# A change to a kernel

A Trainium2 kernel in Tile. Each change is traced through the code before it is run; then its result is given, and at the end why.

## The inputs

From the reference program:

~~~python
D_MODEL = 1024
BATCH = 1
SEQ = 256
DEPTH = 2
N_A_LAYERS = DEPTH // 2
N_B_LAYERS = DEPTH - N_A_LAYERS
POOL_WINDOWS = (2, 4, 8, 16)
N_POOL_GROUPS = len(POOL_WINDOWS)
POOL_GROUP = D_MODEL // N_POOL_GROUPS
HEAD_DIM = 64
N_HEADS = D_MODEL // HEAD_DIM
MOBA_BLOCK = 256
MOBA_TOPK = 3
Q_BLOCK = 128
NUM_BUCKETS = 32
MAX_DISTANCE = 128
D_FF = -(-8 * D_MODEL // (3 * 256)) * 256
EPS = 1e-6
DEPTH_2 = 1
CTX_LEN = 256
GRID_W = 64
HG_HEADS = 4
HG_DK = 128
HG_DV = 128
HG_KEY_WIDTH = HG_HEADS * HG_DK
HG_WIDTH = HG_HEADS * HG_DV
HG_CHUNK = 16
CM_CHUNK = 128
CM_GROUPS = 4
CM_WIDTH = 512
CM_GROUP_DIM = CM_WIDTH // CM_GROUPS
ROWS_PER_CHUNK = CM_CHUNK // GRID_W
SPLIT_IDX = (HG_KEY_WIDTH, 2 * HG_KEY_WIDTH, 3 * HG_KEY_WIDTH, 3 * HG_KEY_WIDTH + HG_WIDTH,
             3 * HG_KEY_WIDTH + 2 * HG_WIDTH, 3 * HG_KEY_WIDTH + 2 * HG_WIDTH + 2 * CM_WIDTH)
D_IN = 3 * HG_KEY_WIDTH + 2 * HG_WIDTH + 2 * CM_WIDTH + 2 * D_MODEL
N_EXPERTS = 64
TOP_K = 8
def setup_inputs(seed=0):
    out = dict(first_inputs(seed))
    for name, value in second_inputs(seed + 1).items():
        if name != "x":
            out[name + "_2"] = value
    return out
def setup_inputs(seed=0):
    import zlib
    import numpy as np
    out = dict(_drawn_inputs(seed))
    spreads = {}
    factors = {'ctx_2': 4.952,
     'c_ctx_2': 5.013,
     'g_post_ffn_2': 4.032,
     'lb_logits_2': 6.733,
     'g_hgrn_out_2': 2.775,
     'cm_ln_b_2': 5.651}
    for name, (base, spread) in spreads.items():
        noise = np.random.default_rng([zlib.crc32(name.encode()), seed]).standard_normal(out[name].shape)
        drawn = base * np.exp(spread * noise) if base else spread * noise
        out[name] = jnp.asarray(drawn.astype(out[name].dtype))
    for name, factor in factors.items():
        out[name] = (out[name] * factor).astype(out[name].dtype)
    return out
~~~

## The kernel

This version passes the check below. Parts that the changes do not touch are left out, as marked.

~~~python
from contextlib import ExitStack
import numpy as np
import concourse.bass as bass
import concourse.tile as tile
from concourse import mybir
from concourse.bass import ds
F32 = mybir.dt.float32
F32R = mybir.dt.float32r
BF = mybir.dt.bfloat16
I32 = mybir.dt.int32
AF = mybir.ActivationFunctionType
ALU = mybir.AluOpType
AX = mybir.AxisListType
# ... lines 14 to 16 left out
D = 1024
T = 256
NF = 22
TAIL = 2
EPS = 1e-6
BIG = 1.0e30
N_EX = 64
# ... lines 24 to 30 stand in the diff
NUNIT = len(UNITS)
def column_plan():
    count = {k: UNITS.count(k) * ROOM[k][0] for k in "HMS"}
    assert sum(count.values()) == N_EX - NFIX and 2 * UNITS[:NFIX // 2].count("F") == NFIX
    at = {"H": 0, "M": count["H"], "S": count["H"] + count["M"]}
    cols, first = [], []
    for k in UNITS[NFIX // 2:]:
        first.append(len(cols))
        for _ in range(ROOM[k][0]):
            cols.extend((at[k], s) for s in range(0, ROOM[k][1], 64))
            at[k] += 1
    return cols, first, count["H"], count["H"] + count["M"]
# ... lines 43 to 47 left out
def weight_plan():
    plan = []
    def ffn(l):
        for fb in range(NF):
            plan.extend([("gate", l, fb), ("up", l, fb)])
            if 0 <= fb - 1 < NF - TAIL:
                plan.append(("down", l, fb - 1))
            if l == 1 and fb in CTX_AT:
                plan.append(CTX_UNITS[CTX_AT.index(fb)])
        plan.extend(("down", l, f) for f in range(NF - TAIL, NF))
# ... lines 58 to 62 left out
    for n, k in (("ff", 4), ("fb", 4), ("hq", 4), ("hi", 4), ("cv", 4), ("cu", 4), ("hg", 4), ("ga", 8), ("gb", 8)):
        plan.extend((n, b) for b in range(k))
    for b in range(4):
        plan.extend([("wa", b), ("wb", b)])
    plan.extend(("out", b) for b in range(8))
    return plan
PLAN = weight_plan()
# ... lines 70 to 76 stand in the diff
F0_SPLITS = (None, None, 0)
POOL_SPLITS = (0, None, 1)
O_SPLITS = (None, None, 0)
O_TAIL = 2
AH2 = 1
FIRST = (3, 3)
# ... lines 83 to 88 left out
LO_PARTS = "vvvvvvvvvvvvvvvgvgvgvgvgvgvgvgvgvgvgvgvgvgvgvgvgvgvgvvvvvvvv"
# ... lines 90 to 92 left out
class Stream:
# ... lines 94 to 104 left out
    def splits(self, upto):
        nc = self.K.nc
        while self.ns <= min(upto, len(PLAN) - 1):
# ... lines 108 to 113 left out
            eng = self.lo or (nc.vector if late < 0 or LO_PARTS[late] == "v" else nc.gpsimd)
            eng.tensor_tensor(l, t, h, op=ALU.subtract)
            self.split[self.ns] = (h, l)
            self.ns += 1
    def get(self, spec, ahead=None):
        assert PLAN[self.nu] == spec, (PLAN[self.nu], spec)
        self.splits(self.nu + (self.ahead if ahead is None else ahead))
# ... lines 121 to 123 left out
class Kern:
    def __init__(self, tc, A, dbg=None):
        self.tc, self.nc, self.A, self.dbg = tc, tc.nc, A, dbg
    def dump(self, name, ap):
        if self.dbg is not None and name in self.dbg:
            self.nc.sync.dma_start(out=self.A["dbg_" + name], in_=ap)
    def psw(self, shape=(128, 512)):
        return self.ps.tile(list(shape), F32, tag="w", bufs=2, name="pw")
    def pst(self, shape=(128, 512)):
        return self.ps.tile(list(shape), F32, tag="t", bufs=2, name="pt")
    def psa(self, shape=(128, 512)):
        return self.ps.tile(list(shape), F32, tag="acc", bufs=4, name="pa")
    def small(self, shape, tag, bufs, dt=F32):
        return self.per.tile(list(shape), dt, tag=tag, bufs=bufs, name=tag)
    def row(self, src, at, n, queue=None):
# ... lines 139 to 152 left out
    def new_ss(self):
        return [self.small([128, 2], "ss", 8) for _ in range(2)]
    def share(self, ss, n):
        self.nc.vector.tensor_scalar(ss[:, 0:1], ss[:, 0:1], 1.0 / n, EPS, op0=ALU.mult, op1=ALU.add)
    def rstd(self, ss, n, shared=False):
        if not shared:
            self.share(ss, n)
        return self.root(ss[:, 1:2], ss[:, 0:1], n)
    def root(self, v, b, n):
# ... lines 162 to 164 left out
        nc.vector.reciprocal(r, r)
        return r
    def newton_rsqrt(self, v, y, t):
        V, P = self.nc.vector, self.nc.gpsimd
        V.tensor_scalar(t.bitcast(I32), v.bitcast(I32), 1, None, op0=ALU.logical_shift_right)
        V.tensor_scalar(y.bitcast(I32), t.bitcast(I32), -1, 0x5F3759DF, op0=ALU.mult, op1=ALU.add)
        for _ in range(3):
# ... lines 172 to 175 left out
    def scaled(self, src, r, g, h, sh=None, eng=None):
        nc = self.nc
        sl = slice(512 * h, 512 * h + 512)
        hx = self.small([128, 512], "hx", 3)
        nc.vector.scalar_tensor_tensor(hx, src[:, sl], r, g[:, sl], op0=ALU.mult, op1=ALU.mult)
        if sh is not None:
            (eng or nc.vector).tensor_tensor(hx, hx, sh[:, sl], op=ALU.add)
# ... lines 183 to 190 left out
    def t4_parts(self, pt, c, h, dst):
# ... lines 192 to 194 left out
        self.nc.vector.tensor_tensor(lo[o], pt, hi[o], op=ALU.subtract)
    def fm(self, out, w, act, nk=8, off=0):
        wh, wl = w
        ah, al = act
        for p, (a, b) in enumerate(((wh, ah), (wl, ah), (wh, al))):
# ... lines 200 to 203 left out
    def tm(self, out, act, k, c, w, lo, n, first, last):
        wh, wl = w
        ah, al = act
        cs = slice(128 * c, 128 * c + 128)
        for p, (a, b) in enumerate(((ah, wh), (ah, wl), (al, wh))):
            self.nc.tensor.matmul(out, a[:, k, cs], b[:, lo:lo + n], start=(first and p == 0), stop=(last and p == 2))
    def rows_product(self, nm, act, n_units, tail=TAIL):
        acc = [[self.psa() for _ in range(2)] for _ in range(2)]
        head, at, ws = n_units - tail, [0], {}
# ... lines 213 to 229 left out
    def boundary(self, rest, res, sums, root, half, hT, fills, ahead=1):
        self.ws.lo = self.nc.gpsimd
# ... lines 232 to 234 left out
        def parts(c, h):
            self.t4_parts(pt[c, h], c, h, hT)
# ... lines 237 to 268 left out
        self.ws.lo = None
        self.late = [lambda r=r: self.ada_post(*r) for r in late if r is not None]
    def boundary_early(self, rest, res, sums, root, half, hT, fills, splits):
# ... lines 272 to 278 left out
        self.ws.lo = self.nc.gpsimd
# ... lines 280 to 287 left out
        ps, posts = {}, []
        def fill(nb, h):
            if h == 0:
                ps[nb] = self.psa()
            post = self.ada_half(nb, ps[nb], h)
            if h == 1:
                posts.append(lambda: self.ada_post(*post))
# ... lines 295 to 310 left out
        self.ws.lo = None
# ... lines 312 to 329 left out
    def run(self):
        tc, nc, A = self.tc, self.nc, self.A
        with ExitStack() as ctx:
            ctx.enter_context(tc.manual_schedule())
            self.per = per = ctx.enter_context(tc.tile_pool(name="per", bufs=1))
            self.ps = ctx.enter_context(tc.tile_pool(name="ps", bufs=1, space=PSUM))
# ... lines 336 to 347 left out
            with ExitStack() as ws_ctx:
# ... lines 349 to 357 left out
                self.ep = ctx.enter_context(tc.tile_pool(name="ep", bufs=1, side="right", reuse_waits="tile"))
# ... lines 359 to 366 left out
        self.sc = self.small([128, 8, 32], "sc", 1)
# ... lines 368 to 371 left out
    def ada_load(self, nb, tile):
        nc, A = self.nc, self.A
        two = lambda src: bass.AP(tensor=src.tensor, offset=src.offset, ap=[[0, 2], [1, 512]])
        at = 32 * (nb % 2)
# ... lines 376 to 391 left out
        ps = psum()
# ... lines 393 to 401 left out
    def ada_post(self, nb, ps, mo, gt):
# ... lines 403 to 406 left out
        if gt is not None:
            nc.vector.scalar_tensor_tensor(mo, mo, 1.0 if kind in (1, 4) else 0.0, gt, op0=ALU.add, op1=ALU.mult)
        at = {0: 1, 1: 0, 2: 4, 3: 5, 4: 6, 5: 7}[kind]
# ... lines 410 to 413 left out
    def lower_bounds(self, p):
# ... lines 415 to 419 left out
        def work():
# ... lines 421 to 423 left out
            nc.vector.tensor_tensor(l0, l0, m, op=ALU.subtract)
            nc.vector.tensor_tensor(l1, l1, m, op=ALU.subtract)
            nc.scalar.activation(l, l, AF.Exp)
            nc.vector.tensor_tensor(m, l0, l1, op=ALU.add)
            nc.vector.reciprocal(m, m)
# ... lines 429 to 450 left out
    def ada_fills(self, *nbs):
        f = [lambda nb=nb: self.ada(nb, self.psa) for nb in nbs]
        return f[:-1], [], f[-1:], []
    def pool_mixer(self, p):
# ... lines 455 to 458 left out
        ps = self.psa()
        for _ in range(NWARM):
            nc.tensor.matmul(ps[:, 0:256], z[:, 0:128], z[:, 0:256], start=True, stop=True)
        hs = [slice(512 * e, 512 * e + 512) for e in range(2)]
        g = self.small([128, 1024], "grow", 3)
        pm = p.tile([128, 4, 384], F32, tag="bias", name="pm")
        def gains(e):
            src = A["norm_mixer"]
            nc.sync.dma_start(out=g[:, hs[e]], in_=bass.AP(tensor=src.tensor, offset=src.offset + 512 * e, ap=[[0, 128], [1, 512]]))
        for c in range(2):
            for sl in hs:
# ... lines 470 to 475 left out
        sc = self.row(A["pool_scale"], 0, 1024, nc.sync)
# ... lines 477 to 485 left out
        def gained(c, e):
            nc.vector.tensor_tensor(h[:, c, hs[e]], x[:, c, hs[e]], g[:, hs[e]], op=ALU.mult)
        r = []
        for c in range(2):
            self.squares(x[:, c, :], ss[c])
            r.append(self.rstd(ss[c], 1024))
# ... lines 492 to 501 left out
        for i in range(4):
            nc.vector.tensor_tensor(pw[:, i], pw[:, i], sc[:, None, 256 * i:256 * i + 256].to_broadcast([128, 2, 256]), op=ALU.mult)
# ... lines 504 to 506 left out
        for b in range(8):
            ps = self.psw([128, 256])
# ... lines 509 to 512 left out
        nc.scalar.activation(self.sc[:, :, 0:2], self.cc, AF.Silu)
        self.warm(AF.Sqrt)
        def rest(c, nb):
            acc = self.psa()
            for gg in range(2):
                grp = 2 * nb + gg
                for cc in range(2):
                    nc.tensor.matmul(acc[:, 256 * gg:256 * gg + 256], dT[:, 2 * grp + cc, 128 * c:128 * c + 128],
                                     pw[:, grp, cc, :], start=(cc == 0), stop=(cc == 1))
# ... lines 522 to 525 left out
        self.dump("x_pool", self.x)
    def ffn(self, l, inside):
# ... lines 528 to 531 left out
        for fb in range(NF):
            ps = self.psw()
# ... lines 534 to 541 left out
            if fb == 1:
                acc.extend([self.psa() for _ in range(2)] for _ in range(2))
            if 0 <= fb - 1 < NF - TAIL:
# ... lines 545 to 550 left out
        self.ws.lo = self.nc.gpsimd
        ws = [self.ws.get(("down", l, f), NF - f + DOWN_AHEAD[l]) for f in range(NF - TAIL, NF)]
        early = ((0, 0), (0, 1), (1, 0))[:FIRST[l]]
        for c, nb in early:
            for f, w in zip(range(NF - TAIL, NF - 1), ws):
                down(f, c, nb, w)
        def rest(c, nb):
            if (c, nb) not in early:
                for f, w in zip(range(NF - TAIL, NF - 1), ws):
                    down(f, c, nb, w)
            down(NF - 1, c, nb, ws[-1])
            return acc[c][nb]
# ... lines 563 to 571 stand in the diff
        nc.scalar.copy(ah[:, 0, :], a)
        nc.gpsimd.tensor_tensor(al[:, 0, :], a, ah[:, 0, :], op=ALU.subtract)
        return ah, al
    def first_ffn(self, p):
        inside = {fb: [] for fb in range(NF)}
        def ada(nb):
            def go():
# ... lines 579 to 591 left out
        inside[1].append(work)
        inside[2].append(store)
        for i, fb in enumerate((6, 9, 12, 15)):
            inside[fb].append(lambda i=i: load_bias(i))
        slots = [0, 1, 3, 4, 7, 10, 13, 14, 16, 17, 18, 19, 20, 21]
        for nb in range(1, 8):
            a, b = slots[2 * nb - 2:2 * nb]
            inside[a].append(load(nb))
            inside[b].append(lambda nb=nb: half[nb]())
            if nb < 6:
                inside[b + 2].append(ada(nb))
        inside[2].append(self.lbt[0])
        inside[3].append(self.lbt[1])
        inside[19].append(rows)
        inside[20].append(rows2)
# ... lines 607 to 610 left out
        self.dump("x_ffn0", self.x)
    def bias_table(self, p):
        nc, A = self.nc, self.A
        oh = p.tile([32, 384], F32, tag="oh", name="oh")
        rb = p.tile([32, 16], F32, tag="rb", name="rb")
        ng = p.tile([16, 384], F32, tag="ng", name="ng")
        nc.gpsimd.dma_start(out=oh, in_=A["bucket"])
# ... lines 618 to 620 left out
        def work():
            ps = self.pst([16, 384])
            nc.tensor.matmul(ps, rb, oh, start=True, stop=True)
# ... lines 624 to 633 left out
    def attention(self, p):
# ... lines 635 to 639 left out
        hq = tuple(p.tile([128, 8, 256], F32R, tag="hq", bufs=2, name="hq") for _ in range(2))
        hx = {}
        for b in range(8):
            ps = self.psw([128, 256])
# ... lines 644 to 652 left out
        qT = [p.tile([128, 8, 256], F32, tag="qT", bufs=2, name="qT") for _ in range(2)]
        nc.gpsimd.memset(qT[0][64:128], 0.0)
        nc.gpsimd.memset(qT[1][0:64], 0.0)
        acc = [[self.psa() for _ in range(2)] for _ in range(2)]
# ... lines 657 to 664 left out
        self.dump("kT", kT)
        self.dump("v", v)
# ... lines 667 to 669 left out
        def queries(b):
            ps = self.psw([128, 256])
# ... lines 672 to 674 left out
        def scores(hp):
            S[hp] = [self.psa([128, 384]) for _ in range(2)]
# ... lines 677 to 680 left out
        def largest(hp):
# ... lines 682 to 688 left out
            for c, sl, n in halves:
                nc.vector.reduce_max(mx[hp][:, c, :], s[hp][:, :, sl], axis=AX.X)
# ... lines 691 to 696 left out
        def divide(hp):
            t, m = s[hp], sm[hp]
            nc.vector.reciprocal(m, m)
            for c, sl, n in halves:
                nc.vector.tensor_tensor(t[:, :, sl], t[:, :, sl], m[:, c, :, None].to_broadcast([128, 2, n]),
                                        op=ALU.mult)
        def turn(hp):
            pts[hp] = []
            for e in range(2):
                pp = (self.psw, self.pst)[e]([128, 384])
# ... lines 707 to 710 left out
                pts[hp].append(t)
        def values(hp):
# ... lines 713 to 719 left out
            nc.vector.tensor_tensor(oT[1][:, hp, :], po, oT[0][:, hp, :], op=ALU.subtract)
        parts = {"e": exps, "s": scores, "l": largest, "d": divide, "v": values, "t": turn}
        late = {"e": 2, "s": 1, "l": 1, "d": 2, "v": 3, "t": 2}
        step = None
        self.ws.lo = nc.gpsimd
# ... lines 725 to 745 left out
    def second_ffn(self, p):
# ... lines 747 to 807 left out
        for nb, at in ADA_AT:
# ... lines 809 to 828 left out
        def states():
            self.S = self.per.tile([128, 2, 4, 128], F32, tag="acc8", name="S")
            for d in range(2):
                ps = self.psw([128, 4, 128])
                for h in range(4):
                    hs = slice(128 * h, 128 * h + 128)
# ... lines 835 to 880 left out
    def tile8(self, shape, dt=F32):
        return self.ep.tile(list(shape), dt, tag="ex", bufs=NEX, name="ex")
# ... lines 883 to 888 left out
    def mixer(self):
# ... lines 890 to 976 left out
        side = branches()
# ... lines 978 to 1065 left out
    def gelu2(self, z, dst=None):
        nc = self.nc
        t = self.scratch()[:, 0:z.shape[-1]]
        dst = t if dst is None else dst
# ... lines 1070 to 1075 left out
    def hgrn(self, kf, qT, vt, cs):
# ... lines 1077 to 1079 left out
        for _ in range(2):
            t = self.tile8([128, 2, 4, 256])
            nc.gpsimd.memset(t, 0.0)
            kq.append((t[:, 0], t[:, 1]))
        bk = self.tile8([128, 2, 4, 256])
        b, kT = bk[:, 0], bk[:, 1]
        at = self.tile8([128, 2, 4, 256])
# ... lines 1087 to 1092 left out
        for d in range(2):
# ... lines 1094 to 1108 left out
            def near():
                K, Q = pair()
                nc.vector.tensor_tensor(blk(Q, 16), blk(b, 16), blk(b, 16)[:, :, mid:mid + 1].to_broadcast([128, 64, 16]),
                                        op=ALU.subtract)
# ... lines 1113 to 1117 left out
            def level(L):
                v = lambda t: flat(t).rearrange("p (m two l) -> p m two l", two=2, l=L)
                M = 512 // L
                lst = L - 1 if d == 0 else 0
                tot = v(b)[:, :, src, lst:lst + 1].to_broadcast([128, M, L])
                K, Q = pair()
                Ks, Qt = v(K)[:, :, src, :], v(Q)[:, :, tgt, :]
                nc.vector.tensor_tensor(Ks, tot, v(b)[:, :, src, :], op=ALU.subtract)
# ... lines 1126 to 1131 left out
            def prod(KQ, m):
                K, Q = KQ
                for c in range(2):
# ... lines 1135 to 1138 left out
                    nc.vector.copy_predicated(at[:, c, :, sl],
                                              m[:, None, :].to_broadcast([128, 4, 128]).bitcast(I32), ps)
# ... lines 1141 to 1148 left out
            yield
            for i, L in enumerate((16, 32, 64, 128)):
                cur = level(L)
                yield
# ... lines 1153 to 1157 left out
            yield
            across(prev)
            yield
            if po is None:
                po = [self.psa() for _ in range(2)]
            for c in range(2):
                sl = slice(128 * c, 128 * c + 128)
                for h in range(4):
                    hs = slice(128 * h, 128 * h + 128)
                    terms = [(at[:, c, h, sl], vt[:, c, hs]), (e1[:, h, sl], self.S[:, d, h, :])]
                    if c == tgt:
                        terms.append((at[:, src, h, sl], vt[:, src, hs]))
                    for j, (l, r) in enumerate(terms):
                        nc.tensor.matmul(po[c][:, hs], l, r, start=first[c],
                                         stop=(d == 1 and h == 3 and j == len(terms) - 1), skip_group_check=True)
                        first[c] = False
            yield
        return po
    def post(self, ctx, ws_ctx):
        nc, x = self.nc, self.x
        V = nc.vector
# ... lines 1179 to 1181 left out
        yg = self.yg
# ... lines 1183 to 1185 left out
        while step():
            pass
        self.warm(AF.Sqrt)
        self.h2 = h2 = self.per.tile([128, 2, 2, 1024], F32R, tag="h16", name="h2")
# ... lines 1190 to 1192 left out
        self.br, self.tri8 = tmp[:, 0:64], tmp[:, 64:128].rearrange("p (a b) -> p a b", a=8)
        lg = tmp[:, 128:256].rearrange("p (c e) -> p c e", c=2)
        br = self.A["b_router"]
        nc.gpsimd.dma_start(out=self.br, in_=bass.AP(tensor=br.tensor, offset=0, ap=[[0, 128], [1, 64]]))
        nc.gpsimd.dma_start(out=self.tri8, in_=self.A["tri8"])
        self.ei = self.small([64, 4], "ei", 1)
        nc.gpsimd.dma_start(out=self.ei, in_=self.A["eidx"])
        self.at = self.small([128, 128], "lower", 1)
        nc.gpsimd.dma_start(out=self.at, in_=self.A["colat"])
        self.loads(3 + NEX - 4)
        hs = [slice(512 * h, 512 * h + 512) for h in range(2)]
        def gain(c, nb, acc):
            V.tensor_tensor(yg[:, c, hs[nb]], acc, GP1[:, hs[nb]], op=ALU.mult)
        def sums(c, h, r):
            sl = hs[h]
            V.scalar_tensor_tensor(x[:, c, sl], yg[:, c, sl], r, x[:, c, sl], op0=ALU.mult, op1=ALU.add)
        def gains(c, h, eng):
            sl = hs[h]
            eng.tensor_tensor(yg[:, c, sl], x[:, c, sl], G2[:, sl], op=ALU.mult)
        def resid(c, h, r, eng):
            sums(c, h, r)
            gains(c, h, eng)
        def sqx(c, h):
            self.square(x[:, c, hs[h]], sx[c][:, h:h + 1])
# ... lines 1217 to 1226 stand in the diff
                pts[c, h] = self.pst([128, 4, 128])
                for k in range(4):
                    nc.tensor.transpose(pts[c, h][:, k, :], yg[:, c, 512 * h + 128 * k:512 * h + 128 * k + 128], self.ident)
        def copies(c, *eng):
            for h in range(2):
                o = h2T[:, 4 * h:4 * h + 4, 128 * c:128 * c + 128]
                eng[h](o, pts[c, h])
# ... lines 1234 to 1245 left out
        acc.append(first(1, 1))
# ... lines 1247 to 1257 left out
        self.eq = ctx.enter_context(self.tc.tile_pool(name="eq", bufs=1, side="left", reuse_waits="tile"))
        self.ep2 = ctx.enter_context(self.tc.tile_pool(name="ep2", bufs=1, side="left", reuse_waits="tile"))
        self.h2T = h2T = self.eq.tile([128, 8, 256], F32, tag="xg", bufs=1, name="h2T")
        self.loads(3 + NEX - 4 + NEX2)
        self.lg, pl = lg, self.psa([128, 2, 64])
        def logits(c):
            for k in range(8):
                nc.tensor.matmul(pl[:, c, :], h2T[:, k, 128 * c:128 * c + 128], wrt[:, k, :], start=(k == 0), stop=(k == 7))
        def scores(c):
            nc.scalar.activation(lg[:, c, :], pl[:, c, :], AF.Sigmoid)
# ... lines 1268 to 1275 left out
        self.shared = self.shared_products()
        self.fill(GU_AT[0])
        for h in range(2):
            second(1, h, r1)
        flip(1)
        copies(1, nc.scalar.copy, nc.scalar.copy)
        choose = self.choices()
# ... lines 1283 to 1293 stand in the diff
        nc = self.nc
# ... lines 1295 to 1307 stand in the diff
            sg = sel[:, c, :].rearrange("p (g e) -> p g e", e=8)
            for i in range(8):
                V.max(m8[:, c, i, :], sg[:, i, :])
            V.tensor_tensor(gs[:, c, :], m8[:, c, :, 0], m8[:, c, :, 1], op=ALU.add)
            V.max(top[:, c, :], gs[:, c, :])
            V.tensor_copy(g8[:, c, 0:4], top[:, c, 0:4])
            V.match_replace(gn[:, c, :], g8[:, c, :], gs[:, c, :], -3.0e38)
            V.tensor_tensor(gn[:, c, :], gn[:, c, :], gs[:, c, :], op=ALU.is_equal)
            V.copy_predicated(sg, gn[:, c, :, None].to_broadcast([128, 8, 8]).bitcast(I32),
                              self.low[:, :, None].to_broadcast([128, 8, 8]))
# ... lines 1318 to 1327 stand in the diff
        pp = self.pst([128, 2, 64])
# ... lines 1329 to 1357 stand in the diff
        for c in range(2):
            pt = self.pst([128, 2, 128])
            for f in range(2):
                nc.tensor.transpose(pt[:, f, :], act[c][:, 128 * f:128 * f + 128], self.ident)
            aT.append(keep[:, 256 * c:256 * c + 256].rearrange("p (f t) -> p f t", f=2))
            nc.scalar.copy(aT[c], pt)
        self.acc = [[self.psa() for nb in range(2)] for c in range(2)]
        def down(c, nb):
            for f in range(2):
                nc.tensor.matmul(self.acc[c][nb], aT[c][:, f, :], w[2][:, 1024 * f + 512 * nb:1024 * f + 512 * nb + 512],
                                 start=False, stop=(f == 1), skip_group_check=True)
        self.down = down
        yield
    def placement(self):
        nc, M, ei = self.nc, self.M, self.ei
        V = nc.vector
        tmp = _Arena(self.small([128, 512], "hx", 3))
        t = lambda n: tmp.tile([64, n])
        idx, given, key0 = ei[:, 0:1], ei[:, 2:3], ei[:, 3:4]
        ranks, bases = self.at[0:64, 0:NCOL], self.at[0:64, 64:64 + NCOL]
        n = N_EX - NFIX
        pc = self.pst([64, n + 1])
        for c in range(2):
            nc.tensor.matmul(pc[:, 0:n], self.ones[:, 0:64], M[:, c, 0:n], start=(c == 0), stop=(c == 1))
        for c in range(2):
            nc.tensor.matmul(pc[:, n:n + 1], M[:, c, :], self.ones[:, 0:1], start=(c == 0), stop=(c == 1))
        keys, key, rank, cnt = t(n), t(1), t(1), t(1)
        V.scalar_tensor_tensor(keys, pc[:, 0:n], float(N_EX), self.iota[0:64, 0:n], op0=ALU.mult, op1=ALU.subtract)
        V.scalar_tensor_tensor(key, pc[:, n:n + 1], float(N_EX), key0, op0=ALU.mult, op1=ALU.add)
        V.tensor_scalar(keys, keys, key, None, op0=ALU.is_gt)
        V.reduce_sum(rank, keys, axis=AX.X)
        V.tensor_copy(cnt, pc[:, n:n + 1])
        oe, ob = t(NCOL), t(NCOL)
        V.tensor_scalar(oe, ranks, rank, None, op0=ALU.is_equal)
        V.tensor_tensor(ob, oe, bases, op=ALU.mult)
        yield
# ... lines 1394 to 1400 left out
        V.tensor_tensor(less, less, given, op=ALU.mult)
        V.scalar_tensor_tensor(room, room, -64.0, less, op0=ALU.add, op1=ALU.add)
        V.tensor_tensor(cnt, cnt, room, op=ALU.add)
        self.val = self.small([64, 8], "val", 1)
        V.tensor_scalar(self.val[:, 0:4], self.iota[0:64, 0:4], float(CAP), cnt, op0=ALU.mult, op1=ALU.is_lt)
        V.tensor_scalar(room, room, 1000.0, None, op0=ALU.add)
        V.tensor_scalar(self.val[:, 4:8], self.iota[0:64, 0:4], -float(CAP), room, op0=ALU.mult, op1=ALU.add)
        yield
        self.slotp = self.small([128, 2, NCOL], "slotp", 1)
        self.Wp = self.small([128, 2, NCOL], "Wp", 1)
        yield from self.columns(oe, ob, 0.0, self.slotp, self.Wp, tmp.tile([64, 2, 128]))
    def columns(self, oe, ob, off, slots, W, tt):
        nc = self.nc
        for src, dst in ((self.slot, slots), (self.W, W)):
# ... lines 1415 to 1418 left out
            yield
            px = self.pst(dst.shape)
            for c in range(2):
                nc.tensor.matmul(px[:, c, :], tt[:, c, :], oe, start=True, stop=(dst is W))
                if dst is slots:
                    nc.tensor.matmul(px[:, c, :], self.ones[0:64, :], ob, start=False, stop=True)
            if dst is slots:
# ... lines 1426 to 1428 left out
            yield
    def overflow(self):
        nc, ei, val = self.nc, self.ei, self.val
        tmp = _Arena(self.small([128, 512], "hx", 3))
        t = lambda tag, shape: tmp.tile(list(shape))
        ne = t("ne", (64, 1))
        nc.vector.reduce_sum(ne, val[:, 0:4], axis=AX.X)
        yield
        po = self.pst([64, 1])
        nc.tensor.matmul(po, self.upper[0:64, 0:64], ne, start=True, stop=True)
        oh = t("ohl", (64, 4, NLIST))
        rk = t("rkl", (64, 1))
        for b in range(4):
            nc.vector.tensor_scalar(rk, po, float(b), None, op0=ALU.add)
            nc.vector.tensor_scalar(oh[:, b, :], self.iota[0:64, 0:NLIST], rk, val[:, b:b + 1],
                                    op0=ALU.is_equal, op1=ALU.mult)
        yield
        pe = self.pst([1, NLIST + 1])
        for b in range(4):
            nc.tensor.matmul(pe[:, 0:NLIST], ei[:, 0:1], oh[:, b, :], start=(b == 0), stop=(b == 3))
# ... lines 1449 to 1453 left out
        nc.vector.tensor_tensor(oe, oh[:, 0, :], oh[:, 1, :], op=ALU.add)
        nc.vector.tensor_scalar(ob, oh[:, 0, :], val[:, 4:5], None, op0=ALU.mult)
        for b in range(1, 4):
            if b > 1:
                nc.vector.tensor_tensor(oe, oe, oh[:, b, :], op=ALU.add)
            nc.vector.scalar_tensor_tensor(ob, oh[:, b, :], val[:, 4 + b:5 + b], ob, op0=ALU.mult, op1=ALU.add)
        self.slotx = self.small([128, 2, NLIST], "slotx", 1)
        self.Wx = self.small([128, 2, NLIST], "Wx", 1)
        yield from self.columns(oe, ob, -1000.0, self.slotx, self.Wx, t("tt", (64, 2, 128)))
    def load_unit(self, n):
        u = n - NFIX // 2
        if u < 0:
            idx = [N_EX - NFIX + 2 * n + e for e in range(2)]
        else:
            idx = self.entry(self.plan, FIRST_COL[u], ROOM[UNITS[n]][0])
        self.ex[n] = [[] for _ in idx]
        yield from self.load_experts(idx, self.ex[n])
    def load_experts(self, idx, ws):
        src = self.A["ex"]
        for i in range(3):
            for e, x in enumerate(idx):
# ... lines 1475 to 1477 left out
                ws[e].append(w)
                yield 1
    def entry(self, li, lo, n):
        return [self.nc.values_load(li[0:1, lo + j:lo + j + 1] if isinstance(lo, int) else li[0:1, ds(lo + j, 1)],
                                    engines=[ET.SP], min_val=0, max_val=N_EX - 1) for j in range(n)]
    def tiles(self):
        for i in range(3):
            if i == 2:
                for n in range(DOWN_AT):
                    yield from self.load_unit(n)
                self.wsh.append(self.tile_ex())
            self.nc.sync.dma_start(out=self.wsh[i], in_=self.A["exs"][:, 2048 * i:2048 * i + 2048])
            yield 1
        for n in range(DOWN_AT, NUNIT):
            yield from self.load_unit(n)
    def loads(self, upto):
        if self.nload == 0:
            self.feed = self.tiles()
        while self.nload < upto:
            self.nload += 1
            if next(self.feed, 0) == 0:
                break
    def experts(self):
# ... lines 1501 to 1505 left out
        def onehot(units, iota=self.iota):
            oh = self.small([128, 2, 256], "hx", 3, F32R)
            ow = pair[turn[0] % 2]
            turn[0] += 1
            for j, (slot, W) in enumerate(units):
                n = slot.shape[-1]
                shape = [128, 2, n, 128 // n]
# ... lines 1513 to 1520 stand in the diff
            for k0 in range(0, 8, 2):
                ps = self.pst([128, 2, 256])
                for j in range(2):
                    k = k0 + j
                    for i in range(4):
                        nc.tensor.matmul(ps[:, j, 0:m], self.h2[:, i // 2, i % 2, 128 * k:128 * k + 128],
                                         oh[:, i % 2, 0:m],
# ... lines 1528 to 1532 left out
            return xg, ow
        def front(ws, xg, j, inside={}):
            r, o = 128 // len(ws), 128 * j
            gu = self.psw()
            for k in range(8):
                for f in inside.get(k, ()):
                    f()
# ... lines 1540 to 1548 stand in the diff
            r = 128 // len(ws)
            for c, nb in ((0, 0), (0, 1), (1, 0)):
                scatter(c, nb)
            pt = self.pst([128, 2, 128])
            for f in range(2):
                nc.tensor.transpose(pt[:, f, :], act[:, 128 * f:128 * f + 128], self.ident)
            aT = self.small([128, 2, 128], "al", TAIL + 1)
            nc.scalar.copy(aT, pt)
            pt = self.pst([128, 256])
            for c in range(2):
                nc.tensor.transpose(pt[:, 128 * c:128 * c + 128], ow[:, c, 128 * j:128 * j + 128], self.ident)
            scatter(1, 1)
            sw = self.small([128, 1], "sw", 2)
            oT = self.small([128, 2, 128], "ah", TAIL + 1, F32R)
            nc.vector.reduce_sum(sw, pt, axis=AX.X)
# ... lines 1564 to 1566 left out
            for nb in range(2):
                y = self.psw()
                for f in range(2):
                    for e, w in enumerate(ws):
# ... lines 1571 to 1575 left out
                nc.vector.scalar_tensor_tensor(yl[:, sl], y, sw, yh[:, sl], op0=ALU.mult, op1=ALU.subtract)
            return oT, yh, yl
        def scatter(oT, *y, start=False):
            def go(c, nb, parts=(0, 1)):
                sl = slice(512 * nb, 512 * nb + 512)
                for i in parts:
# ... lines 1582 to 1590 left out
        def columns(n, given):
            u = n - NFIX // 2
            if u < 0:
                sl = slice(N_EX - NFIX + 2 * n, N_EX - NFIX + 2 * n + 2)
                return given[:, :, sl], self.W[:, :, sl]
            sl = slice(FIRST_COL[u], (FIRST_COL + [NCOL])[u + 1])
            return self.slotp[:, :, sl], self.Wp[:, :, sl]
        def two(n, given=None):
            return [columns(n + j, self.slot if given is None else given) for j in range(2)]
# ... lines 1600 to 1615 stand in the diff
            if n % 2 == 1 and n + 1 < NUNIT:
                oh = onehot(two(n + 1))
            pend = scatter(*(back(ws, act, grp[1], n % 2, pend) if n else back(ws, act, grp[1], 0)), start=(n == 0))
            next(side, None)
            if n == 0:
                next(side)
            if n == DOWN_AT:
                done += 1
                for c in range(2):
                    for nb in range(2):
                        self.down(c, nb)
                GP2 = self.row(self.rows, 7 * 1024, 1024)
            self.loads(done + NEX + NEX2 + 12)
        all4(pend)
        n = nc.values_load(self.li[0:1, NLIST:NLIST + 1], min_val=0, max_val=NLIST - 1)
        with tc.For_i(0, n, 2) as i:
            ws = [[], []]
            for _ in self.load_experts(self.entry(self.li, i, 2), ws):
                pass
            grp = gather(*onehot([(self.slotx[:, :, ds(i, 2)], self.Wx[:, :, ds(i, 2)])]), 1)
            all4(scatter(*back(ws, front(ws, grp[0], 0), grp[1], 0)))
        self.warm(AF.Sqrt)
        acc, x, ss = self.acc, self.x, self.new_ss()
        o = q.tile([128, 2, 1024], F32, tag="xg", bufs=1, name="fo")
# ... lines 1640 to 1658 left out
class _Arena:
    def __init__(self, t):
        self.t, self.at = t, 0
    def tile(self, shape):
        n = int(np.prod(shape[1:]))
        v = self.t[0:shape[0], self.at:self.at + n]
        self.at += n
        assert self.at <= self.t.shape[-1]
        if len(shape) > 2:
            names = "abcd"[:len(shape) - 1]
            v = v.rearrange("p (%s) -> p %s" % (" ".join(names), " ".join(names)),
                            **{k: int(d) for k, d in zip(names, shape[1:])})
        return v
def _prepare(I):
# ... lines 1673 to 1678 left out
    gu, dn = I["w_gate_up"], I["w_down"]
# ... lines 1680 to 1682 left out
    def unit(s):
        k = s[0]
        if k == "gate":
            return fmblk(gu[s[1]], s[2])
        if k == "up":
            return fmblk(gu[s[1]], NF + s[2])
# ... lines 1689 to 1706 left out
        if k in ("wa", "wb"):
            w = I["w_branch_a_2" if k == "wa" else "w_branch_b_2"][0]
            return np.concatenate([fmblk(w, 2 * s[1]), fmblk(w, 2 * s[1] + 1)], axis=1)
# ... lines 1710 to 1717 left out
    A["ex"] = n2(np.concatenate([
        I["w_expert_gu_2"][0].reshape(N_EX, 8, 128, 512).transpose(0, 2, 1, 3).reshape(N_EX, 128, 4096),
        I["w_expert_down_2"][0].reshape(N_EX, 2, 128, 1024).transpose(0, 2, 1, 3).reshape(N_EX, 128, 2048)], axis=2))
    A["exs"] = n2(np.concatenate([sgu.reshape(8, 128, 512).transpose(1, 0, 2).reshape(128, 4096),
                                  sdn.reshape(2, 128, 1024).transpose(1, 0, 2).reshape(128, 2048)], axis=1))
# ... lines 1723 to 1737 left out
    A["cst"] = n2(np.concatenate([np.eye(128), upper, np.ones((128, 128)), iota, np.full((128, 1), -BIG)], axis=1))
    A["lower"] = n2(upper.T)
    pm = np.zeros((256, 4, 256), np.float64)
    for g, win in enumerate((2, 4, 8, 16)):
# ... lines 1742 to 1745 left out
    A["poolm"] = n2(np.concatenate([pm[0:128], pm[128:256, :, 128:256]], axis=2))
# ... lines 1747 to 1750 left out
    oh = np.zeros((32, 384), f32)
    for m in range(127, 383):
        oh[bucket[m], m] = 1.0
    A["bucket"] = oh
# ... lines 1755 to 1758 left out
    same = lambda L: (ar[:, None] // L) == (ar[None, :] // L)
    s, t = ar[:, None], ar[None, :]
    for d in range(2):
# ... lines 1762 to 1764 left out
        for i, L in enumerate((16, 32, 64)):
            mc[:, 3 + 4 * d + i] = same(2 * L) & ~same(L) & le
    wsp = I["w_spatial_2"][0].transpose(2, 0, 1).reshape(128, 512)
    A["mcst"] = n2(np.concatenate([mc.reshape(128, 1280), wsp, np.broadcast_to(I["g_hgrn_out_2"][0], (128, 128))], axis=1))
    tri8 = np.zeros((128, 8, 8), f32)
    tri8[:] = (np.arange(8)[None, :] < np.arange(8)[:, None])[None]
    A["tri8"] = tri8
    ei = np.ones((64, 4), f32)
    ei[:, 0] = np.arange(64)
    ei[:, 2] = ei[:, 0] < N_EX - NFIX
    ei[:, 3] = -ei[:, 0] - 1.0e6 * (1.0 - ei[:, 2])
    at = np.zeros((128, 128), f32)
    at[:, 0:NCOL] = [r for r, _ in COLS]
    at[:, 64:64 + NCOL] = [-s for _, s in COLS]
    A["colat"] = at
    A["eidx"] = ei
    return A
def kernel(**inputs):
# ... lines 1783 to 1789 stand in the diff
        Kern(tc, A).run()
    r = _run(nc, [arrays], core_ids=[0])
    return r.results[0]["out"].reshape(1, T, D)
~~~

## The check

Each version is built for the chip and then run in the instruction-level simulator with its race detector on. The run must end, and the outputs must be finite and agree with the reference within bounds. A version can fail by a data race, a semaphore race, a deadlock, NaN or inf, wrong values, a read of memory that it has not written, or a refusal by the build. The simulator fills memory that was never written with NaN and refuses most reads of bytes that still belong to an earlier tile. Tile gives a tile its slot at its first write; tiles of one tag take their slots in the order in which the code first writes them, while other ready work may be reordered; a deadlock over slots is found when the kernel is built.

## Change 1, to the kernel above

~~~diff
--- before.py
+++ after.py
@@ -24,7 +24,7 @@
 CAP = 64
 NLIST = 32
 NEX = 11
-NEX2 = 6
+NEX2 = 8
 NFIX = 8
 UNITS = "FFFFSSMHMSMMHMSMMHMSMMMHSMMM"
 ROOM = {"F": (2, 64), "H": (1, 128), "M": (2, 64), "S": (4, 32)}
@@ -70,7 +70,7 @@
 GB_LOADS = (0, 0, 1, 1, 1, 3, 2, 2)
 MERGE_LOADS = (2, 3, 3, 3, 4, 4, 4, 5)
 OUT_LOADS = (5, 5, 6, 6)
-GU_AT = (4, 1, 2, 2)
+GU_AT = (3, 2, 5, 6)
 DOWN_AT = 9
 POOL_FILLS, O_FILLS = ((), ((0, 0),), ((0, 1),)), ((), ((9, 0), (9, 1)), ())
 F0_FILLS = (((6, 0), (6, 1)), ((7, 0), (7, 1)), ())
@@ -563,9 +563,9 @@
         return rest
     def swiglu(self, ps):
         nc = self.nc
-        sil = self.small([128, 256], "sil", 2)
+        sil = self.small([128, 256], "sil", 1)
         nc.scalar.activation(sil, ps[:, 0:256], AF.Silu)
-        a = self.small([128, 256], "a32", 2)
+        a = self.small([128, 256], "a32", 1)
         nc.vector.tensor_tensor(a, sil, ps[:, 256:512], op=ALU.mult)
         ah = self.small([128, 1, 256], "ah", TAIL + 1, F32R)
         al = self.small([128, 1, 256], "al", TAIL + 1, F32R)
@@ -1217,10 +1217,12 @@
         def second(c, h, r):
             sl = hs[h]
             V.scalar_tensor_tensor(yg[:, c, sl], yg[:, c, sl], r, sh2[:, sl], op0=ALU.mult, op1=ALU.add)
-        def parts(c):
+        def high(c):
             for sl in hs:
                 nc.scalar.copy(h2[:, 0, c, sl], yg[:, c, sl])
-                nc.gpsimd.tensor_tensor(h2[:, 1, c, sl], yg[:, c, sl], h2[:, 0, c, sl], op=ALU.subtract)
+        def low(c, h, eng):
+            sl = hs[h]
+            eng.tensor_tensor(h2[:, 1, c, sl], yg[:, c, sl], h2[:, 0, c, sl], op=ALU.subtract)
         pts = {}
         def flip(c):
             for h in range(2):
@@ -1283,11 +1285,15 @@
         choose(0)
         self.fill(GU_AT[1])
         logits(1)
-        parts(0)
+        high(0)
+        for h in range(2):
+            low(0, h, V)
         scores(1)
+        high(1)
+        low(1, 1, nc.gpsimd)
         self.warm(AF.Silu)
-        parts(1)
         choose(1)
+        low(1, 0, V)
         self.fill(GU_AT[2])
         self.dump("xl2", x)
     def choices(self):
@@ -1295,13 +1301,11 @@
         V = nc.vector
         tmp = _Arena(self.small([128, 1024], "grow", 3))
         t3 = lambda shape=(128, 2, 64): tmp.tile(list(shape))
-        br, tri8, lg = self.br, self.tri8, self.lg
+        br, lg = self.br, self.lg
         sel, m8, gs, g8, gn = t3(), t3((128, 2, 8, 8)), t3((128, 2, 8)), t3((128, 2, 8)), t3((128, 2, 8))
-        top, rep, wsum = t3((128, 2, 8)), t3(), t3((128, 2))
+        top, rep, self.wsum = t3((128, 2, 8)), t3(), t3((128, 2))
         self.slot1 = t3()
         self.M = M = self.small([128, 2, 64], "M", 1)
-        ws = self.small([128, 2, 2, 64], "sc", 1)
-        self.W, self.slot = W, _ = ws[:, 0], ws[:, 1]
         V.memset(g8[:, :, 4:8], -3.0e38)
         def go(c):
             V.tensor_tensor(sel[:, c, :], lg[:, c, :], br, op=ALU.add)
@@ -1318,10 +1322,6 @@
             V.max(top[:, c, :], sel[:, c, :])
             V.match_replace(rep[:, c, :], top[:, c, :], sel[:, c, :], -3.0e38)
             V.tensor_tensor(M[:, c, :], rep[:, c, :], sel[:, c, :], op=ALU.not_equal)
-            V.tensor_tensor(W[:, c, :], lg[:, c, :], M[:, c, :], op=ALU.mult)
-            V.reduce_sum(wsum[:, c:c + 1], W[:, c, :], axis=AX.X)
-            V.reciprocal(wsum[:, c:c + 1], wsum[:, c:c + 1])
-            V.tensor_scalar(W[:, c, :], W[:, c, :], wsum[:, c:c + 1], 2.5, op0=ALU.mult, op1=ALU.mult)
         return go
     def route(self):
         nc, M = self.nc, self.M
@@ -1329,29 +1329,36 @@
         nc.tensor.matmul(pp[:, 0, :], self.upper, M[:, 0, :], start=True, stop=True)
         nc.tensor.matmul(pp[:, 1, :], self.ones, M[:, 0, :], start=True, stop=False)
         nc.tensor.matmul(pp[:, 1, :], self.upper, M[:, 1, :], start=False, stop=True)
-        for _ in self.shared:
-            pass
         nc.vector.scalar_tensor_tensor(self.slot1, pp, 1.0, M, op0=ALU.add, op1=ALU.mult)
-        self.dump("W", self.W)
+    def weights(self):
+        nc, M, lg, wsum = self.nc, self.M, self.lg, self.wsum
+        ws = self.small([128, 2, 2, 64], "sc", 1)
+        W, slot = ws[:, 0], ws[:, 1]
+        nc.vector.tensor_tensor(W, lg, M, op=ALU.mult)
+        nc.vector.reduce_sum(wsum, W, axis=AX.X)
+        nc.vector.reciprocal(wsum, wsum)
+        nc.vector.scalar_tensor_tensor(W, W, 2.5, wsum[:, :, None].to_broadcast([128, 2, 64]),
+                                       op0=ALU.mult, op1=ALU.mult)
+        nc.vector.tensor_scalar(slot, self.slot1, -1.0, None, op0=ALU.add)
+        self.dump("W", W)
+        self.W, self.slot = W, slot
     def fill(self, n):
         for _ in range(n):
             next(self.shared)
     def shared_products(self):
-        self.gu = []
-        for c in range(2):
-            self.gu.append(self.psw())
-            for k in range(8):
-                self.nc.tensor.matmul(self.gu[c], self.h2T[:, k, 128 * c:128 * c + 128],
-                                      self.wsh[k // 4][:, 512 * (k % 4):512 * (k % 4) + 512], start=(k == 0), stop=(k == 7))
-                yield
+        self.gu = [self.psw() for _ in range(2)]
+        for c, k in [(c, 4 * h + k) for h in range(2) for c in range(2) for k in range(4)]:
+            self.nc.tensor.matmul(self.gu[c], self.h2T[:, k, 128 * c:128 * c + 128],
+                                  self.wsh[k // 4][:, 512 * (k % 4):512 * (k % 4) + 512], start=(k == 0), stop=(k == 7))
+            yield
     def shared_expert(self):
         nc, w, gu = self.nc, self.wsh, self.gu
         sil, act, aT = [], [], []
         for c in range(2):
-            sil.append(self.small([128, 256], "sil", 2))
+            sil.append(self.small([128, 256], ("sil", "ah")[c], (1, TAIL + 1)[c]))
             nc.scalar.activation(sil[c], gu[c][:, 0:256], AF.Silu)
         for c in range(2):
-            act.append(self.small([128, 256], "a32", 2))
+            act.append(self.small([128, 256], ("a32", "al")[c], (1, TAIL + 1)[c]))
             nc.vector.tensor_tensor(act[c], sil[c], gu[c][:, 256:512], op=ALU.mult)
         yield
         keep = self.small([128, 1024], "grow", 3)
@@ -1513,8 +1520,14 @@
                 view = lambda t: t[:, :, 128 * j:128 * j + 128].rearrange("p c (n s) -> p c n s", n=n)
                 nc.vector.tensor_tensor(view(oh), iota[:, None, None, 0:128 // n].to_broadcast(shape),
                                         slot[:, :, :, None].to_broadcast(shape), op=ALU.is_equal)
-                nc.gpsimd.tensor_tensor(view(ow), view(oh), W[:, :, :, None].to_broadcast(shape), op=ALU.mult)
+                if W is not None:
+                    nc.gpsimd.tensor_tensor(view(ow), view(oh), W[:, :, :, None].to_broadcast(shape), op=ALU.mult)
             return oh, ow
+        def weighted(oh, ow, units):
+            for j, (_, W) in enumerate(units):
+                n = W.shape[-1]
+                view = lambda t: t[:, :, 128 * j:128 * j + 128].rearrange("p c (n s) -> p c n s", n=n)
+                nc.gpsimd.tensor_tensor(view(ow), view(oh), W[:, :, :, None].to_broadcast([128, 2, n, 128 // n]), op=ALU.mult)
         def gather(oh, ow, n):
             xg = q.tile([128, 8, 256], F32, tag="xg", bufs=1, name="xg")
             m = 128 * n
@@ -1540,9 +1553,9 @@
                 for e, w in enumerate(ws):
                     nc.tensor.matmul(gu[r * e:r * e + r, :], xg[:, k, o + r * e:o + r * e + r],
                                      w[k // 4][:, 512 * (k % 4):512 * (k % 4) + 512], start=(k == 0), stop=(k == 7))
-            sil = self.small([128, 256], "sil", 2)
+            sil = self.small([128, 256], "sil", 1)
             nc.scalar.activation(sil, gu[:, 0:256], AF.Silu)
-            act = self.small([128, 256], "a32", 2)
+            act = self.small([128, 256], "a32", 1)
             nc.vector.tensor_tensor(act, sil, gu[:, 256:512], op=ALU.mult)
             return act
         def back(ws, act, ow, j, scatter=lambda c, nb: None):
@@ -1600,16 +1613,20 @@
         def sides():
             yield from self.placement()
             yield from self.overflow()
-        side = sides()
-        oh, done = onehot(two(0, self.slot1), self.iota1), 2
-        nc.vector.tensor_scalar(self.slot, self.slot1, -1.0, None, op0=ALU.add)
-        self.shared = self.shared_expert()
-        next(self.shared)
+        side, done = sides(), 2
+        given = [self.slot1[:, :, N_EX - NFIX + 2 * n:][:, :, 0:2] for n in range(2)]
+        oh = onehot([(t, None) for t in given], self.iota1)
+        self.fill(GU_AT[3])
         for n in range(NUNIT):
             ws = self.ex.pop(n)
             done += 3 * len(ws)
             if n % 2 == 0:
                 grp = gather(*oh, 2)
+            if n == 0:
+                self.weights()
+                weighted(*oh, two(0))
+                self.shared = self.shared_expert()
+                next(self.shared)
             act = front(ws, grp[0], n % 2, {} if n else {1: [lambda: next(self.shared)], 3: [lambda: next(side)],
                                                            6: [lambda: next(side)]})
             next(side, None)
@@ -1783,7 +1800,7 @@
     import concourse.bacc as _bacc
     from concourse.bass_utils import run_bass_kernel_spmd as _run
     arrays = _prepare({k: np.asarray(v) for k, v in inputs.items()})
-    nc = _bacc.Bacc("TRN2", target_bir_lowering=False, num_devices=1)
+    nc = _bacc.Bacc("TRN2", target_bir_lowering=False, num_devices=1, dynamic_dma_scratch_size=2048)
     A = {n: nc.dram_tensor(n, a.shape, mybir.dt.from_np(a.dtype), kind="ExternalInput").ap() for n, a in arrays.items()}
     A["out"] = nc.dram_tensor("out", (T, D), F32, kind="ExternalOutput").ap()
     with tile.TileContext(nc) as tc:
~~~

### Trace

1. The diff, hunk by hunk.
 - `NEX2` goes 6 to 8: two more expert weight tiles.
 - `GU_AT` goes (4,1,2,2) to (3,2,5,6): where the shared-expert matmuls are issued.
 - `swiglu`: tags `sil` and `a32` go from 2 bufs to 1.
 - `post`: `parts` becomes `high` (ScalarE) and `low` (VectorE or GpSimd), writing `h2`.
 - `choices`: the W arithmetic is removed, `wsum` is kept on `self`, and `sc` is allocated later.
 - `route`: the drain of `self.shared` is removed. New `weights` makes W and slot. `shared_products` interleaves two `w` PSUM tiles. `shared_expert` borrows tags `ah` and `al`.
 - `experts`: `onehot` accepts W None, `weighted` is new, `front` uses one buf of each tag, and the prologue is reordered.
 - `kernel`: `dynamic_dma_scratch_size=2048`.

2. Space. An expert tile takes a 2048-column load, `[:, 2048 * i:2048 * i + 2048]`, so 2048 x 4 = 8192 bytes per partition. Two more are 16384. The scratch carveout is 16 KiB per partition by default (the Trainium skill, SBUF page), so 2048 gives back 14336. `sil` and `a32` are [128,256] fp32, 1024 bytes each, and one buf less of each gives back 2048. The sum is 16384, exactly the growth. The full total cannot be formed, but the net change is zero.

3. Does the smaller carveout starve GpSimd DMAs? The printed Pool loads are modest: `self.br` with 64 contiguous columns on 128 partitions, `tri8`, `colat`, `eidx`, `bucket`. The skill's DMA page gives 9 write descriptors per engine for a one-run-per-partition transfer. At 16 bytes each, 2048 bytes hold 128 per ring partition. Expert loads go through `nc.sync`, which does not use that ring. The printed DMAs fit; some Pool loads are left out, so a small risk stays.

4. `shared_products` count. The list over h, c, k gives 16 entries: c0 k0-3, c1 k0-3, c0 k4-7, c1 k4-7. The fills are 3+2+5+6 = 16.
 - Fill 0 runs c0 k0-2, before `flip(1)`, and needs only the c=0 columns of `h2T`.
 - Fill 1 runs c0 k3 and c1 k0. `copies(1, ...)` stands before `choose(0)`, so the c=1 columns are written.
 - Fill 2 runs c1 k1-3, c0 k4-5.
 - Fill 3 runs c0 k6-7, c1 k4-7.
 Each `next` issues its matmul before the yield, so 16 calls finish the work without StopIteration. Does another unseen line use `GU_AT[3]`? Lines 1501 to 1505 are left out; every printed use totals exactly 16.

5. PSUM accumulation. `gu[0]` and `gu[1]` are [128,512] fp32, one 2 KiB bank each. Both groups are open at once, but `first_mm` clears only its own bank (the Trainium skill, PSUM page). The groups do not disturb each other. Tag `w` has 2 bufs, both now held from fill 1. Between there and their release the printed users are `pst` (`route`, `gather`) and `psa` (`pl`). The next `psw()` is in `front`, after `next(self.shared)` issued the Silu reads and the multiplies. No cycle follows.

6. `h2T` and `xg` share tag `xg` with bufs=1. `gather` writes `xg` at n=0. The last `h2T` read is in `self.fill(GU_AT[3])`, placed before the loop, so the slot frees on earlier work. Had any product been left over after gather, this would deadlock; step 4 shows none is.

7. `h2` coverage. `high(0)`, `high(1)` write both halves of each c in part 0. `low` runs for (0,0), (0,1), (1,1) and (1,0). All four blocks of part 1 are written before `gather` reads `self.h2[:, i // 2, i % 2, ...]`. `yg` for c=1 has its final value from `second(1, h, r1)`, before `high(1)`. VectorE and GpSimd may both read and write SBUF, and both operands of each subtraction span partitions from 0, so there is no quadrant difference.

8. Early reads of W or slot. Before `weights`, `route` reads M and writes `slot1`; it reads neither W nor slot. The prologue takes `self.slot1[:, :, N_EX - NFIX + 2 * n:][:, :, 0:2]`, columns 56:58 and 58:60, the same as `columns(0)` and `columns(1)`. With W None, `onehot` skips the `ow` write. `gather` passes `ow` on; its visible lines read only `oh` and `h2`. Then `self.weights()` sets `self.W` and `self.slot`, and `weighted(*oh, two(0))` writes both 128-column halves of `ow`. The first reader is `back`, transposing `ow[:, c, 128 * j:...]`, later. `placement`, through `self.columns`, reads `self.slot` and `self.W` only in `next(side)` calls, the first of which is at k=3 of `front`, later too.

9. `weights` arithmetic. `lg`, `M`, `W` are [128,2,64]. `reduce_sum` along X gives [128,2] into `wsum`. `scalar_tensor_tensor` computes (W x 2.5) x (1/sum), where the old form computed (W x 1/sum) x 2.5: a rounding difference only. `slot` is `slot1 - 1`, as before. For the one-hot, an unselected token has slot1 = 0. The old prologue compared the same `slot1` with the same `iota1`, so the values are equal.

10. Lifetimes lengthened: `lg` and the `grow` arena tile holding `wsum` and `slot1`. The arena uses 128+128+16+16+16+16+128+2+128 = 578 of 1024 columns. The next printed `grow` tile is `keep`, written at the k=1 hook, after `weights`. Whatever tag the unseen `tmp` of `lg` has, the reader in `weights` comes before `placement` takes its `hx` tile, and `oh` needs just one of three `hx` slots. `sc` is taken after the old `self.sc` is dead, later than before.

11. Single-buffer `sil` and `a32`. In the loop `front(n)` writes `act` and `back(n)` transposes it before `front(n+1)` writes the next. At n=0, `front` writes `sil` and `a32` after k=7. The shared `sil[0]` was read by its multiply, and the shared `act[0]` by the transposes issued at k=1. `sil[1]` in `ah` and `act[1]` in `al` are 1024 bytes like the tags' other tiles; `back` takes those tags later. In `swiglu`, each reader of `a` precedes the next call. No slot waits on a later instruction.

12. Loads. `self.loads(3 + NEX - 4 + NEX2)` is now 18, with 11 + 8 = 19 slots. The fixed units reach tile 2 + 24 = 26, so `self.plan` is not needed yet. After n=0 the limit is 8+11+8+12 = 39 instead of 37, both beyond 26, at the same point of `side`. Five `next(side)` calls still precede it: k=3, k=6, after `front`, after `back`, and the n=0 one. How `tile_ex` divides the pools is left out.

13. Weighing. No printed line leads to a fault. The riskiest new access is `gather` overwriting the `xg` slot while shared products could remain; `self.fill(GU_AT[3])`, bringing the count to 16, closes it. What remains is the exact space balance, the reduced carveout and the unseen users of `sil`, `a32` and `GU_AT[3]`. The forecast is a pass.

Verdict before the run: it passes the check (chance of passing: 82 in 100).

### Result

The version passed the check. It also gave the right result on a Trainium2 chip.

## Why change 1 passed

A near version deadlocked:

~~~text
DeadlockException: Deadlock detected!
Tile xg_8444 (needed by I-8454, InstTensorCopy from kernel.py::1544) is waiting for a slot of tag 'xg' (without tag= or offset=, a tile's tag is its name) of pool 'eq' (bufs=1); all of that tag's slots are held by h2T_8305.
Tile pt_8465 (needed by I-8466, InstMatmult from kernel.py::1540) is waiting for a slot of tag 't' of pool 'ps' (bufs=2); all of that tag's slots are held by pt_8445, pt_8455.
[cut]
~~~

From that version to this one:

~~~diff
--- before.py
+++ after.py
@@ -71,5 +71,5 @@
 MERGE_LOADS = (2, 3, 3, 3, 4, 4, 4, 5)
 OUT_LOADS = (5, 5, 6, 6)
-GU_AT = (2, 1, 4, 2, 3, 4)
+GU_AT = (3, 2, 5, 6)
 DOWN_AT = 9
 POOL_FILLS, O_FILLS = ((), ((0, 0),), ((0, 1),)), ((), ((9, 0), (9, 1)), ())
@@ -1347,10 +1347,9 @@
             next(self.shared)
     def shared_products(self):
-        self.gu = [self.psa() for _ in range(2)]
-        for k in range(8):
-            for c in range(2):
-                self.nc.tensor.matmul(self.gu[c], self.h2T[:, k, 128 * c:128 * c + 128],
-                                      self.wsh[k // 4][:, 512 * (k % 4):512 * (k % 4) + 512], start=(k == 0), stop=(k == 7))
-                yield
+        self.gu = [self.psw() for _ in range(2)]
+        for c, k in [(c, 4 * h + k) for h in range(2) for c in range(2) for k in range(4)]:
+            self.nc.tensor.matmul(self.gu[c], self.h2T[:, k, 128 * c:128 * c + 128],
+                                  self.wsh[k // 4][:, 512 * (k % 4):512 * (k % 4) + 512], start=(k == 0), stop=(k == 7))
+            yield
     def shared_expert(self):
         nc, w, gu = self.nc, self.wsh, self.gu
@@ -1618,4 +1617,5 @@
         given = [self.slot1[:, :, N_EX - NFIX + 2 * n:][:, :, 0:2] for n in range(2)]
         oh = onehot([(t, None) for t in given], self.iota1)
+        self.fill(GU_AT[3])
         for n in range(NUNIT):
             ws = self.ex.pop(n)
@@ -1626,9 +1626,8 @@
                 self.weights()
                 weighted(*oh, two(0))
-                self.fill(GU_AT[3])
-            act = front(ws, grp[0], n % 2, ({3: [lambda: next(side)], 6: [lambda: next(side)]},
-                                            {1: [lambda: next(self.shared)], 4: [lambda: next(self.shared)]}, {})[min(n, 2)])
-            if n == 0:
-                self.fill(GU_AT[4])
+                self.shared = self.shared_expert()
+                next(self.shared)
+            act = front(ws, grp[0], n % 2, {} if n else {1: [lambda: next(self.shared)], 3: [lambda: next(side)],
+                                                           6: [lambda: next(side)]})
             next(side, None)
             if n % 2 == 1 and n + 1 < NUNIT:
@@ -1637,7 +1636,5 @@
             next(side, None)
             if n == 0:
-                self.fill(GU_AT[5])
                 next(side)
-                self.shared = self.shared_expert()
             if n == DOWN_AT:
                 done += 1
~~~

The easiest place to break was tag `xg`. `h2T` and the `xg` of `gather` share one slot (`tag="xg", bufs=1`), so every read of `h2T` must come ahead of `gather`. `self.fill(GU_AT[3])`, now placed before `for n in range(NUNIT)`, ensures it: 3+2+5+6 = 16, all of 2 token chunks x 8 k.

The near version issued 2+1+4 = 7 products before the loop and 2+3+4 = 9 after `gather`, through the later fills. Its message shows `xg_8444` waiting on the slot held by `h2T_8305`. The two PSUM tiles `pt_8445` and `pt_8455` likely could not be copied out into `xg`, so a third, `pt_8465`, got no slot of tag `t`. Its matmul stood on TensorE ahead of the nine products whose reads would have freed `h2T`. The rule, from the message and the code: a tile cannot wait for a slot whose last reader is itself held up by that wait, as here on TensorE in its fixed order.

The passing order also fits tag `w`: both `gu` tiles are read by `next(self.shared)` before `front` calls `psw()`. `W` and `slot` are made by `self.weights()` before any printed reader, and the added 16384 bytes are matched by 14336 + 2048 given back.

The trace in hindsight. The forecast was right. Step 6, resting on the 16 counted in step 4, decided it; it even named the failure that the near version shows. Recomputed: 578 arena columns, 18 loads against 26, 39 against 37, the 16384-byte balance. Step 3's ring capacity of 128 descriptors was partly a guess about layout, and steps 3, 4, 10 and 12 touch left-out lines. The pass settles the doubts about an unseen `GU_AT[3]` user, space and `tile_ex`; the chip run adds that the smaller scratch gave a right result there.

To carry over. When, under `tc.manual_schedule()`, matmuls are spread as fillers around a tile that takes over a bufs=1 slot, count the fills that stand on TensorE ahead of the work held up by the new tile's wait for that slot and require that they cover every read of the old one.
